# Reordering of the LN1 parameter loads against the weight loads on the sync queue, and finer interleaving of the gathered-row work through the PEER selection code on VectorE

A Trainium2 kernel in raw Bass, reviewed for correctness before it was run.

## The reference

~~~python
import math
import jax, jax.numpy as jnp
from jax import lax
import numpy as np
D_MODEL = 2048
BATCH = 1
SEQ = 512
DEPTH = 1
N_Q_HEADS = 32
N_KV_HEADS = 4
HEAD_DIM = 64
Q_PER_KV = N_Q_HEADS // N_KV_HEADS
WINDOW = 128
BLOCK = 128
ATTN_WIDTH = N_Q_HEADS * HEAD_DIM
KV_WIDTH = N_KV_HEADS * HEAD_DIM
CONV_WIDTH = D_MODEL
CONV_K = 3
N_BRANCHES = 2
Q_OFF = 0
K_OFF = Q_OFF + ATTN_WIDTH
V_OFF = K_OFF + KV_WIDTH
CB_OFF = V_OFF + KV_WIDTH
CC_OFF = CB_OFF + CONV_WIDTH
CH_OFF = CC_OFF + CONV_WIDTH
G_OFF = CH_OFF + CONV_WIDTH
IN_WIDTH = G_OFF + N_BRANCHES * D_MODEL
PEER_HEADS = 8
PEER_N_KEYS = 128
PEER_N_EXPERTS = PEER_N_KEYS * PEER_N_KEYS
PEER_TOPK = 16
PEER_QDIM = 256
PEER_HALF = PEER_QDIM // 2
PEER_CHUNK = 128
LN_EPS = 1e-5
ALPHA = (2.0 * DEPTH) ** 0.25
BETA = (8.0 * DEPTH) ** -0.25
kernel_name = "hybrid_swa_sink_shortconv_peer_deepnorm"
def layer_norm(x, g, b):
    xf = x.astype(jnp.float32)
    mu = jnp.mean(xf, axis=-1, keepdims=True)
    var = jnp.mean(jnp.square(xf - mu), axis=-1, keepdims=True)
    y = (xf - mu) * lax.rsqrt(var + LN_EPS) * g.astype(jnp.float32) + b.astype(jnp.float32)
    return y.astype(x.dtype)
def sliding_window_sink_attention(q, k, v, sinks):
    b_, s_ = q.shape[0], q.shape[1]
    nb = s_ // BLOCK
    qb = q.reshape(b_, nb, BLOCK, N_KV_HEADS, Q_PER_KV, HEAD_DIM)
    kb = k.reshape(b_, nb, BLOCK, N_KV_HEADS, HEAD_DIM)
    vb = v.reshape(b_, nb, BLOCK, N_KV_HEADS, HEAD_DIM)
    def with_prev(t):
        prev = jnp.pad(t, ((0, 0), (1, 0), (0, 0), (0, 0), (0, 0)))[:, :-1]
        return jnp.concatenate([prev, t], axis=2)
    kw = with_prev(kb)
    vw = with_prev(vb)
    scores = jnp.einsum('bnqhgd,bnkhd->bnhgqk', qb, kw).astype(jnp.float32) * (HEAD_DIM ** -0.5)
    qi = jnp.arange(BLOCK)[:, None]
    kj = jnp.arange(2 * BLOCK)[None, :]
    rel = BLOCK + qi - kj
    band = (rel >= 0) & (rel < WINDOW)
    kpos = jnp.arange(nb)[:, None] * BLOCK - BLOCK + kj
    mask = band[None] & (kpos >= 0)[:, None, :]
    scores = jnp.where(mask[None, :, None, None], scores, -jnp.inf)
    sink = sinks.astype(jnp.float32).reshape(N_KV_HEADS, Q_PER_KV)[None, None, :, :, None, None]
    m = jnp.maximum(jnp.max(scores, axis=-1, keepdims=True), sink)
    p = jnp.exp(scores - m)
    denom = jnp.sum(p, axis=-1, keepdims=True) + jnp.exp(sink - m)
    probs = (p / denom).astype(v.dtype)
    out = jnp.einsum('bnhgqk,bnkhd->bnqhgd', probs, vw)
    return out.reshape(b_, s_, ATTN_WIDTH)
def causal_short_conv(u, w):
    return lax.conv_general_dilated(
        u, w[:, None, :].astype(u.dtype), window_strides=(1,), padding=[(CONV_K - 1, 0)],
        dimension_numbers=('NWC', 'WIO', 'NWC'), feature_group_count=u.shape[-1])
def peer_ffn(x, w_q, sub_keys, u_tab, v_tab):
    b_, s_, d_ = x.shape
    t_ = b_ * s_
    xt = x.reshape(t_, d_)
    q = (xt @ w_q).reshape(t_, PEER_HEADS, 2, PEER_HALF)
    s = jnp.einsum('thpc,hpnc->thpn', q, sub_keys).astype(jnp.float32)
    top_s, top_i = lax.top_k(s, PEER_TOPK)
    cand_s = top_s[:, :, 0, :, None] + top_s[:, :, 1, None, :]
    cand_i = top_i[:, :, 0, :, None] * PEER_N_KEYS + top_i[:, :, 1, None, :]
    cand_s = cand_s.reshape(t_, PEER_HEADS, PEER_TOPK * PEER_TOPK)
    cand_i = cand_i.reshape(t_, PEER_HEADS, PEER_TOPK * PEER_TOPK)
    best_s, best_pos = lax.top_k(cand_s, PEER_TOPK)
    expert = jnp.take_along_axis(cand_i, best_pos, axis=-1)
    gate = jax.nn.softmax(best_s, axis=-1)
    nc = t_ // PEER_CHUNK
    def per_block(args):
        xc, ec, gc = args
        u = jnp.take(u_tab, ec, axis=0)
        act = jax.nn.gelu(jnp.einsum('cd,chkd->chk', xc, u).astype(jnp.float32), approximate=False)
        wgt = (gc * act).astype(xc.dtype)
        v = jnp.take(v_tab, ec, axis=0)
        return jnp.einsum('chk,chkd->cd', wgt, v)
    y = lax.map(per_block, (xt.reshape(nc, PEER_CHUNK, d_),
                            expert.reshape(nc, PEER_CHUNK, PEER_HEADS, PEER_TOPK),
                            gate.reshape(nc, PEER_CHUNK, PEER_HEADS, PEER_TOPK)))
    return y.reshape(b_, s_, d_)
def setup_inputs(seed: int = 0) -> dict:
    key = jax.random.key(seed)
    ks = jax.random.split(key, 17)
    f32 = jnp.float32
    nrm = lambda k, shape, scale: jax.random.normal(k, shape, f32) * scale
    x = jax.random.normal(ks[0], (BATCH, SEQ, D_MODEL), f32)
    w_in = nrm(ks[1], (DEPTH, D_MODEL, IN_WIDTH), D_MODEL ** -0.5)
    b_gate = nrm(ks[2], (DEPTH, N_BRANCHES * D_MODEL), 0.02)
    sinks = nrm(ks[3], (DEPTH, N_Q_HEADS), 0.5)
    conv_w = nrm(ks[4], (DEPTH, CONV_K, CONV_WIDTH), CONV_K ** -0.5)
    w_attn_out = nrm(ks[5], (DEPTH, ATTN_WIDTH, D_MODEL), ATTN_WIDTH ** -0.5)
    w_conv_out = nrm(ks[6], (DEPTH, CONV_WIDTH, D_MODEL), CONV_WIDTH ** -0.5)
    w_o = nrm(ks[7], (DEPTH, D_MODEL, D_MODEL), BETA * D_MODEL ** -0.5)
    ln1_g = 1.0 + nrm(ks[8], (DEPTH, D_MODEL), 0.02)
    ln1_b = nrm(ks[9], (DEPTH, D_MODEL), 0.02)
    peer_w_q = nrm(ks[10], (DEPTH, D_MODEL, PEER_HEADS * PEER_QDIM), D_MODEL ** -0.5)
    peer_sub_keys = nrm(ks[11], (DEPTH, PEER_HEADS, 2, PEER_N_KEYS, PEER_HALF), PEER_HALF ** -0.5)
    peer_u = nrm(ks[12], (DEPTH, PEER_N_EXPERTS, D_MODEL), D_MODEL ** -0.5)
    peer_v = nrm(ks[13], (DEPTH, PEER_N_EXPERTS, D_MODEL), BETA)
    ln2_g = 1.0 + nrm(ks[14], (DEPTH, D_MODEL), 0.02)
    ln2_b = nrm(ks[15], (DEPTH, D_MODEL), 0.02)
    return {"x": x, "w_in": w_in, "b_gate": b_gate, "sinks": sinks, "conv_w": conv_w,
            "w_attn_out": w_attn_out, "w_conv_out": w_conv_out, "w_o": w_o,
            "ln1_g": ln1_g, "ln1_b": ln1_b, "peer_w_q": peer_w_q, "peer_sub_keys": peer_sub_keys,
            "peer_u": peer_u, "peer_v": peer_v, "ln2_g": ln2_g, "ln2_b": ln2_b}
def reference(x, w_in, b_gate, sinks, conv_w, w_attn_out, w_conv_out, w_o, ln1_g, ln1_b,
              peer_w_q, peer_sub_keys, peer_u, peer_v, ln2_g, ln2_b):
    b_, s_ = x.shape[0], x.shape[1]
    h = x
    for l in range(DEPTH):
        z = h @ w_in[l]
        q = z[..., Q_OFF:K_OFF].reshape(b_, s_, N_Q_HEADS, HEAD_DIM)
        k = z[..., K_OFF:V_OFF].reshape(b_, s_, N_KV_HEADS, HEAD_DIM)
        v = z[..., V_OFF:CB_OFF].reshape(b_, s_, N_KV_HEADS, HEAD_DIM)
        cb = z[..., CB_OFF:CC_OFF]
        cc = z[..., CC_OFF:CH_OFF]
        ch = z[..., CH_OFF:G_OFF]
        gates = jax.nn.sigmoid((z[..., G_OFF:] + b_gate[l]).astype(jnp.float32)).astype(h.dtype)
        attn = sliding_window_sink_attention(q, k, v, sinks[l]) @ w_attn_out[l]
        conv = (cb * causal_short_conv(cc * ch, conv_w[l])) @ w_conv_out[l]
        merged = gates[..., :D_MODEL] * attn + gates[..., D_MODEL:] * conv
        mixed = merged @ w_o[l]
        h = layer_norm(ALPHA * h + mixed, ln1_g[l], ln1_b[l])
        ffn = peer_ffn(h, peer_w_q[l], peer_sub_keys[l], peer_u[l], peer_v[l])
        h = layer_norm(ALPHA * h + ffn, ln2_g[l], ln2_b[l])
    return h
_drawn_inputs = setup_inputs
def setup_inputs(seed=0):
    import zlib
    import numpy as np
    out = dict(_drawn_inputs(seed))
    spreads = {}
    factors = {'b_gate': 4.781, 'sinks': 8.0, 'ln2_g': 2.788, 'ln2_b': 2.75}
    for name, (base, spread) in spreads.items():
        noise = np.random.default_rng([zlib.crc32(name.encode()), seed]).standard_normal(out[name].shape)
        drawn = base * np.exp(spread * noise) if base else spread * noise
        out[name] = __import__('jax').numpy.asarray(drawn.astype(out[name].dtype))
    for name, factor in factors.items():
        out[name] = (out[name] * factor).astype(out[name].dtype)
    return out
~~~

## The kernel before

This version passed the check below.

Parts that the change does not touch are left out, as marked.

~~~python
import concourse.bass as bass
from concourse import mybir
from contextlib import ExitStack
F32 = mybir.dt.float32
F32R = mybir.dt.float32r
U32 = mybir.dt.uint32
ALU = mybir.AluOpType
ACT = mybir.ActivationFunctionType
AX = mybir.AxisListType
P = 128
D = 2048
SEQ = 512
HALF = 256
TILES = HALF // P
HALVES = SEQ // HALF
KT = D // P
HD = 64
HEADS = 32
KV_HEADS = 4
EPS = 1e-5
ALPHA = 2.0 ** 0.25
NEG = -1e30
LOWEST = -3.4e38
UC = 256
K_OFF = HEADS * HD
V_OFF = K_OFF + KV_HEADS * HD
CB_OFF = V_OFF + KV_HEADS * HD
CC_OFF = CB_OFF + D
CH_OFF = CC_OFF + D
G_OFF = CH_OFF + D
ORDER = (0, 2, 1, 3)
U_K = 0
U_V = 2
U_Q = 3
U_GA = 11
U_CONV = 27
U_GC = 51
U_OUT = 67
U_PQ = 75
UNITS = 83
PH = 8
NK = 128
TOPK = 16
SLOTS = PH * TOPK
ROWS = 2 * SLOTS
RING = 4
OVERLAP = True
START = 32
def build(nc, x, w_in, b_gate, sinks, conv_w, w_attn_out, w_conv_out, w_o, ln1_g, ln1_b,
          peer_w_q, peer_sub_keys, peer_u, peer_v, ln2_g, ln2_b, out):
    ctx = ExitStack()
    with ctx:
        def sb(name, shape, dt=F32):
            return ctx.enter_context(nc.sbuf_tensor(name, shape, dt))
# ... lines 55 to 59 left out
        def sem(name):
            return ctx.enter_context(nc.semaphore(name))
# ... lines 62 to 113 left out
        def by_k(n):
            return n == U_V or U_OUT <= n < U_PQ
        def unit_half(n, c):
            if by_k(n):
# ... lines 118 to 144 left out
        subk = mflat[:, 0:2048].rearrange("p (g c) -> p g c", g=2 * PH)
        ln1 = aT[:, :, :].rearrange("p k t -> p (k t)").rearrange("p (a d) -> p a d", a=2)
        h1 = cT[:, :, :].rearrange("p k t -> p (k t)").rearrange("p (t d) -> p t d", t=TILES)
        hs = [h0[:, :, :], h1]
        dense_ps = [ctx.enter_context(nc.psum_tensor(f"dense_ps{i}", [P, 2, HALF], F32)) for i in range(4)]
        score_ps = [ctx.enter_context(nc.psum_tensor(f"score_ps{i}", [P, 2, 2 * P], F32)) for i in range(2)]
        oT_ps = ctx.enter_context(nc.psum_tensor("oT_ps", [P, 2 * P], F32))
        o_ps = ctx.enter_context(nc.psum_tensor("o_ps", [P, 4, HD], F32))
# ... lines 153 to 164 left out
        xres_in = sem("xres_in")
        ln1_in = sem("ln1_in")
        masks_ok = sem("masks_ok")
        const_ok = sem("const_ok")
# ... lines 169 to 172 left out
        tr_done = sem("tr_done")
        dense_ready = sem("dense_ready")
        dense_out = sem("dense_out")
        kv_shift = sem("kv_shift")
# ... lines 177 to 215 left out
        CONV_STEPS = (9, 7)
# ... lines 217 to 224 left out
        out_v = out.rearrange("b (t p) d -> p (b t) d", p=P)
        u_tab = peer_u.rearrange("l e d -> (l e) d")
        v_tab = peer_v.rearrange("l e d -> (l e) d")
        @block.sync
        def _(sp):
            sp.dma_start(h0[:, :, :], x_v[:, 0:TILES, :]).then_inc(x_in, 16)
            sp.dma_start(vecs_in[0:32, :], b_gate.rearrange("l (c p) -> (l c) p", p=P)).then_inc(small_in, 16)
            sp.dma_start(vecs_in[32:80, :], conv_w.rearrange("l w (c p) -> (l w c) p", p=P)).then_inc(small_in, 16)
            sp.dma_start(sink[:, :], sinks[0, :].partition_broadcast(P)).then_inc(small_in, 16)
            sp.dma_start(subk, peer_sub_keys.rearrange("l h a n c -> n (l h a) c")).then_inc(small_in, 16)
            def load(n, slot, src, col, b):
                if b:
                    sp.wait_ge(dense_ready, n - 1)
                else:
                    sp.wait_ge(w_lo_ready, n * 2 - 2)
                sp.sem_inc(went_on, 1)
                sp.dma_start(wbuf[slot][:, :, :], src[:, :, bass.ds(col, UC)]).then_inc(w_ready[slot], 16)
            for b in range(HALVES):
                n0 = UNITS * b
                if b:
                    sp.wait_ge(dense_ready, U_OUT)
                    sp.dma_start(h1, x_v[:, TILES:2 * TILES, :]).then_inc(x_in, 16)
                    sp.wait_ge(dense_ready, UNITS)
                    sp.dma_start(ln2[:, 0, :], ln2_g[0, :].partition_broadcast(P)).then_inc(ln2_in, 16)
                    sp.dma_start(ln2[:, 1, :], ln2_b[0, :].partition_broadcast(P)).then_inc(ln2_in, 16)
                for u in range(2):
                    n = n0 + U_K + u
                    if n >= 2:
                        sp.wait_ge(dense_ready, n - 1)
                    for c in range(2):
                        for twice in range(2):
                            col = K_OFF + (2 * u + c) * HD
                            sp.dma_start(wbuf[n % 2][:, :, c * P + twice * HD:c * P + (twice + 1) * HD],
                                         w_in_v[:, :, col:col + HD]).then_inc(k_ready[u], 16)
                load(n0 + U_V, (n0 + U_V) % 2, w_in_v, V_OFF, b)
                with sp.Fori(0, 4) as i:
                    for c in range(2):
                        n = n0 + U_Q + c
                        load(n + 2 * i, n % 2, w_in_v, i * (2 * UC) + c * UC, b)
                with sp.Fori(0, 8) as i:
                    for c, (src, col) in enumerate(((w_in_v, G_OFF), (wa_v, 0))):
                        n = n0 + U_GA + c
                        load(n + 2 * i, n % 2, src, i * UC + col, b)
                with sp.Fori(0, 4) as i:
                    for c in range(6):
                        n = n0 + U_CONV + c
                        load(n + 6 * i, n % 2, w_in_v, i * (2 * UC) + (CB_OFF + (c % 3) * D + (c // 3) * UC), b)
                with sp.Fori(0, 8) as i:
                    for c, (src, col) in enumerate(((w_in_v, G_OFF + D), (wc_v, 0))):
                        n = n0 + U_GC + c
                        load(n + 2 * i, n % 2, src, i * UC + col, b)
                sp.wait_ge(dense_ready, n0 + U_OUT)
                sp.dma_start(ln1[:, 0, :], ln1_g[0, :].partition_broadcast(P)).then_inc(ln1_in, 16)
                sp.dma_start(ln1[:, 1, :], ln1_b[0, :].partition_broadcast(P)).then_inc(ln1_in, 16)
                if b:
                    sp.dma_start(h1, x_v[:, TILES:2 * TILES, :]).then_inc(xres_in, 16)
                for base, src in ((U_OUT, wo_v), (U_PQ, wq_v)):
                    with sp.Fori(0, 4) as i:
                        for c in range(2):
                            n = n0 + base + c
                            load(n + 2 * i, n % 2, src, i * (2 * UC) + c * UC, b)
        @block.gpsimd
        def _(pool):
            pool.memset(ident[:, :], 0.0).then_inc(masks_ok, 1)
            pool.memset(mask[:, :, :], 0.0).then_inc(masks_ok, 1)
            pool.iota(iota[:, :], [[1, TOPK]], base=0, channel_multiplier=0,
                      allow_small_or_imprecise_dtypes=True).then_inc(masks_ok, 1)
            pool.wait_ge(masks_ok, 3)
            pool.affine_select(out=ident[:, :], in_=ident[:, :], compare_op=ALU.not_equal, fill=1.0,
                               base=0, pattern=[[-1, P]], channel_multiplier=1).then_inc(masks_ok, 1)
            pool.affine_select(out=mask[:, :, :], in_=mask[:, :, :], compare_op=ALU.is_gt, fill=NEG,
                               base=0, pattern=[[0, 2], [1, 2 * P]], channel_multiplier=-1).then_inc(masks_ok, 1)
            pool.wait_ge(masks_ok, 5)
            pool.affine_select(out=mask[:, :, :], in_=mask[:, :, :], compare_op=ALU.is_ge, fill=NEG,
                               base=P, pattern=[[0, 2], [-1, 2 * P]], channel_multiplier=1).then_inc(masks_ok, 1)
            pool.wait_ge(masks_ok, 6)
            pool.memset(mask[:, 0, 0:P], NEG).then_inc(masks_ok, 1)
            for q in range(2 * U_PQ + 3, 2 * UNITS):
                n, c = q // 2, q % 2
                pool.wait_ge(w_hi_ready, q + 1)
                pool.wait_ge(w_lo_ready, q)
                nc.gpsimd.tensor_tensor(w_lo[c][:, :, :], unit_half(n, c), w_hi[c][:, :, :].bitcast(F32), ALU.subtract
                                        ).then_inc(w_lo_ready, 1)
            for t in range(HALVES * TILES):
                b = t // TILES
                pool.wait_ge(expert_ready, t + 1)
                for part, tab in ((0, u_tab), (1, v_tab)):
                    row0 = t * ROWS + part * SLOTS
                    with pool.Fori(0, 4) as i:
                        for c in range(2):
                            pool.wait_ge(row_used, 32 * i + (row0 - 16 + 16 * c + START))
                            nc.gpsimd.tensor_copy(cols[:, c, :], expert[:, b, t % TILES, bass.ds(i * 32 + 16 * c, 16)]
                                                  ).then_inc(cols_ready, 1)
                            pool.wait_ge(cols_ready, 2 * i + (row0 // 16 + c + 1))
                            for j in range(16):
                                g = row0 + 16 * c + j
                                pool.wait_ge(row_used, 32 * i + (g - RING + 1 + START))
                                pool.sem_inc(went_on, 1)
                                pool.indirect_dma_start(
                                    out=row[j % RING][:, :], out_offset=None, in_=tab[:, :],
                                    in_offset=bass.IndirectOffsetOnAxis(ap=cols[:, c, j:j + 1], axis=0),
                                ).then_inc(row_in[j % RING], 16)
        @block.scalar
        def _(act):
            def move_setup():
                act.wait_ge(setup_ready, 1)
                act.activation(vecs[:, :], oT_ps[:, 0:80], ACT.Copy).then_inc(setup_done, 1)
                for q in range(4):
                    act.wait_ge(setup_ready, 2 + q)
                    act.activation(skT[:, 4 * q:4 * q + 4, :].rearrange("p g n -> p (g n)"),
                                   dense_ps[q][:, :, :].rearrange("p c t -> p (c t)"), ACT.Copy).then_inc(setup_done, 1)
            def move_transposes(call):
                for r in range(8):
# ... lines 338 to 340 left out
            def split_hi(n, c, per=0, i=0):
# ... lines 342 to 349 left out
                if n and c == 1:
                    act.wait_ge(dense_ready, per * i + n)
                act.activation(part_of(n, w_hi[c]), unit_half(n, c), ACT.Copy).then_inc(w_hi_ready, 1)
            def peer_tile(t, stage_of):
# ... lines 354 to 365 left out
            for b in range(HALVES):
# ... lines 367 to 373 left out
                if b:
                    act.wait_ge(dense_ready, n0 + 1)
                    act.activation(kT[:, :, 0:P], kT[:, :, HALF:HALF + P], ACT.Copy).then_inc(kv_shift, 1)
                    act.activation(v[:, 0, :], v[:, TILES, :], ACT.Copy).then_inc(kv_shift, 1)
# ... lines 378 to 380 left out
                for u in range(2):
                    n = n0 + U_K + u
                    if first:
                        split_hi(n + 1, 0)
                    act.wait_ge(dense_ready, n + 1)
                    act.activation(kT[:, 2 * u:2 * u + 2, P:P + HALF], dense_ps[n % 4][:, :, :], ACT.Copy
                                   ).then_inc(dense_out, 1)
# ... lines 388 to 390 left out
                if first:
                    split_hi(n + 1, 0)
                act.wait_ge(dense_ready, n + 1)
                act.activation(v[:, 1:1 + TILES, :], dense_ps[n % 4][:, :, :], ACT.Copy).then_inc(dense_out, 1)
                if first:
# ... lines 396 to 403 left out
                with act.Fori(0, 2) as i:
                    for u in range(4):
                        n = n0 + U_Q + u
                        if u % 2 == 0:
                            act.activation(keys[:, u // 2, :],
                                           kT[:, bass.ds(2 * i + u // 2, 1), :].rearrange("p o k -> p (o k)"),
                                           ACT.Copy).then_inc(keys_ready, 1)
                        act.wait_ge(dense_ready, 4 * i + (n + 1))
                        act.activation(stage[n % 4][:, :, :], dense_ps[n % 4][:, :, :], ACT.Copy).then_inc(dense_out, 1)
                        for t in range(TILES):
# ... lines 414 to 431 left out
                def split_m_hi(r):
                    act.activation(act_hi[:, 2 * r:2 * r + 2, :], mT[:, 2 * r:2 * r + 2, :], ACT.Copy).then_inc(m_hi, 1)
                def gate_units(base, group, bias, i, ahead=True):
                    for c in range(4):
                        n = n0 + base + c
                        act.wait_ge(dense_ready, 4 * i + (n + 1))
                        act.wait_ge(gate_step, group(c // 2, i))
                        if c % 2 == 0:
# ... lines 440 to 457 left out
                with act.Fori(0, 2) as i:
                    for c in range(12):
                        n = n0 + U_CONV + c
                        act.wait_ge(dense_ready, 12 * i + (n + 1))
                        act.wait_ge(conv_step, 4 * CONV_STEPS[b] * i + (conv0[b] + CONV_STEPS[b] * ((c - 4) // 3 + 1) + START))
                        act.activation(stage[n % 4][:, :, :], dense_ps[n % 4][:, :, :], ACT.Copy).then_inc(dense_out, 1)
# ... lines 464 to 476 left out
                if first:
                    split_m_hi(7)
                    split_hi(U_OUT + 1, 0)
                for part in range(2):
                    for c in range(4):
                        n = n0 + U_OUT + 4 * part + c
                        act.wait_ge(dense_ready, n + 1)
                        act.wait_ge(out_step, 8 * b + 4 * part + c - 3 + START)
                        act.activation(stage[n % 4][:, :, :], dense_ps[n % 4][:, :, :], ACT.Copy).then_inc(dense_out, 1)
# ... lines 486 to 494 left out
                def query_units(i, part=0):
                    for c in range(4):
                        n = n0 + U_PQ + 4 * part + c
                        act.wait_ge(dense_ready, 4 * i + (n + 1))
                        act.activation(stage[n % 4][:, :, :], dense_ps[n % 4][:, :, :], ACT.Copy).then_inc(dense_out, 1)
                        if first:
# ... lines 501 to 524 left out
        def _(pe):
# ... lines 526 to 562 left out
            def half_T(n, src, c, per=0, i=0, k0=0, k1=KT):
# ... lines 564 to 573 left out
                if k1 == KT:
                    if c:
                        last.then_inc(dense_ready, 1)
                    elif n < UNITS:
                        last.then_inc(half_used, 1)
# ... lines 579 to 582 left out
            def unit_tokens(n, src, per=0, i=0):
                begin(n, per, i)
                if n < UNITS:
                    for c in range(2):
                        pe.wait_ge(w_lo_ready, (2 * per) * i + (2 * n + c + 1))
                        for t in range(TILES):
                            tok = slice(t * P, (t + 1) * P)
                            for k in range(c * KT // 2, (c + 1) * KT // 2):
                                last = passes(dense_ps[n % 4][:, t, :],
# ... lines 592 to 594 left out
                                              opens=t == 0, closes=t == TILES - 1)
                        last.then_inc(dense_ready if c else half_used, 1)
                    return
                for t in range(TILES):
                    for k in range(KT):
                        last = nc.tensor.matmul(dense_ps[n % 4][:, t, :], src[:, k, t * P:(t + 1) * P],
                                                wbuf[n % 2][:, k, :], start=(k == 0), stop=(k == KT - 1))
                last.then_inc(dense_ready, 1)
            for b in range(HALVES):
                n0 = UNITS * b
# ... lines 605 to 691 left out
                with pe.Fori(0, 2) as i:
                    for c in range(4):
                        unit_tokens(n0 + U_OUT + c, acts if not b else mT, 4, i)
                transposes(2 * b + 1, hs[b])
                pe.wait_ge(tr_done, 16 * b + 16)
# ... lines 697 to 711 left out
        def _(dve):
            V = nc.vector
            class Rows:
                def __init__(self, on, t, part, per, i, base=0):
                    self.on, self.t, self.part, self.per, self.i, self.at = on, t, part, per, i, base
                def use(self, count):
                    if not self.on:
                        return
# ... lines 720 to 781 left out
            for b in range(HALVES):
# ... lines 783 to 788 left out
                else:
                    Rows(rows_on, 0, 0, 0, 0).use(16)
                with dve.Fori(0, 2) as i:
                    rows = Rows(rows_on, 0, 0, 56, i, base=16)
                    for u in range(4):
                        for t in range(TILES):
                            s = 16 * b + 2 * u + t
                            for at, h in enumerate(ORDER):
# ... lines 797 to 799 left out
                                V.tensor_tensor_reduce(out=sm[:, h, :], in0=score_ps[at // 2][:, at % 2, :],
                                                       in1=mask[:, 1 if b or t else 0, :], scale=-(HD ** -0.5),
                                                       scalar=3.0e38, op0=ALU.add, op1=ALU.min,
                                                       accum_out=nmax[:, h:h + 1]).then_inc(masked, 1)
                                rows.use(1)
                            dve.wait_ge(masked, 32 * i + (4 * (s + 1) + START))
                            heads = bass.ds(16 * i + 4 * u, 4)
# ... lines 807 to 813 left out
                            if first:
                                split_lo(2 * (UNITS * b + U_Q + u + 1) + t + 1, 4, i)
                            rows.use(2)
                            dve.wait_ge(rden_ready, 8 * i + (s + 1))
                            dve.wait_ge(o_ready, 8 * i + (s + 1))
                            dve.wait_ge(oT_ready, 8 * i + (s + START))
                            V.tensor_tensor(attn.rearrange("p (h d) -> p h d", h=4),
                                            o_ps[:, :, :],
                                            rden[:, :].unsqueeze(2).to_broadcast([P, 4, HD]), ALU.mult
                                            ).then_inc(attn_ready, 1)
                            rows.use(1)
                            if first:
                                to = (slice(None), bass.ds(8 * i + 2 * u, 2), slice(t * P, (t + 1) * P))
# ... lines 827 to 831 left out
                with dve.Fori(0, 4) as i:
                    rows = Rows(rows_on, 0, 1, 12, i)
                    for g in range(2):
                        n = UNITS * b + U_GA + 2 * g
                        if first:
                            split_lo(2 * n + 3, 4, i)
                            split_lo(2 * n + 4, 4, i)
                        rows.use(3)
                        dve.wait_ge(dense_out, 4 * i + (n + 2))
                        V.tensor_tensor(mT[:, bass.ds(4 * i + 2 * g, 2), :], stage[n % 4][:, :, :],
                                        stage[(n + 1) % 4][:, :, :], ALU.mult).then_inc(gate_step, 1)
                        rows.use(3)
                        if first:
                            split_lo(2 * n + 5, 4, i)
                            split_lo(2 * n + 6, 4, i)
                cs = CONV_STEPS[b]
                with dve.Fori(0, 2) as i:
                    rows = Rows(rows_on, 0, 1, 40, i, base=48)
                    for c in range(4):
                        n = UNITS * b + U_CONV + 3 * c
# ... lines 852 to 863 left out
                        V.tensor_tensor(uconv[:, :, 2:2 + HALF], sC[:, :, :], sH[:, :, :], ALU.mult
                                        ).then_inc(conv_step, 1)
                        rows.use(4)
                        step(2)
                        dve.sem_inc(went_on, 1)
# ... lines 869 to 891 left out
                        else:
                            V.tensor_tensor(cT[:, ch, :], sC[:, :, :], sB[:, :, :], ALU.mult).then_inc(conv_step, 1)
                        rows.use(6)
                if rows_on:
                    finish_tile(0)
# ... lines 897 to 901 left out
                def conv_gates(i, part=0):
                    rows = Rows(rows_on, 1, 0, 32, i)
                    for g in range(2):
                        n = UNITS * b + U_GC + 12 * part + 2 * g
                        if first:
# ... lines 907 to 910 left out
                            split_lo(2 * n + 4, 4, i)
                        rows.use(8)
                        dve.wait_ge(dense_out, 4 * i + (n + 2))
                        V.tensor_tensor(stage[n % 4][:, :, :], stage[n % 4][:, :, :],
# ... lines 915 to 917 left out
                        V.tensor_tensor(to, to, stage[n % 4][:, :, :], ALU.add).then_inc(gate_step, 1)
                        rows.use(8)
                        if first:
                            split_lo(2 * n + 5, 4, i)
                            if not (part and g):
                                split_lo(2 * n + 6, 4, i)
                if first:
# ... lines 925 to 927 left out
                    split_m_lo(7)
                    split_lo(2 * (U_OUT + 1))
                else:
                    with dve.Fori(0, 4) as i:
# ... lines 932 to 936 left out
                def add_out(i, part=0):
                    rows = Rows(rows_on, 1, 1, 28, i)
                    for c in range(4):
                        n = UNITS * b + U_OUT + 4 * part + c
                        to = hs[b][:, :, bass.ds(i * (4 * UC) + (4 * part + c) * UC, UC)]
                        dve.wait_ge(dense_out, 4 * i + (n + 1))
                        V.scalar_tensor_tensor(out=to, in0=to, scalar=ALPHA, in1=stage[n % 4][:, :, :],
                                               op0=ALU.mult, op1=ALU.add).then_inc(out_step, 1)
                        rows.use(7)
                        if c % 2:
                            dve.wait_ge(out_step, 4 * i + (8 * b + 4 * part + c + 1 + START))
                            dve.sem_inc(went_on, 1)
                            for t in range(TILES):
                                V.bn_stats(bst[:, t, bass.ds(2 * i + (2 * part + c // 2), 1), :]
                                           .rearrange("p o s -> p (o s)"),
                                           hs[b][:, t, bass.ds(i * (4 * UC) + (4 * part + c - 1) * UC, 2 * UC)]
                                           ).then_inc(stats_step, 1)
                        if first:
                            split_lo(2 * n + 3)
                            if 4 * part + c < 7:
                                split_lo(2 * n + 4)
                if first:
                    add_out(0)
                    add_out(0, 1)
                else:
                    with dve.Fori(0, 2) as i:
                        add_out(i)
                ln_rows = Rows(rows_on, 1, 1, 0, 0, base=56)
                for t in range(TILES):
                    dve.wait_ge(stats_step, 10 * b + 8)
                    V.bn_aggr(mv[:, t, :], bst[:, t, :, :].rearrange("p c s -> p (c s)")).then_inc(stats_step, 1)
                ln_rows.use(1)
                dve.wait_ge(sd_ready, b + 1)
                V.reciprocal(rstd[:, :], sd[:, :]).then_inc(ln_step, 1)
                dve.wait_ge(ln_step, 5 * b + 1)
                dve.wait_ge(ln1_in, 32 * (b + 1))
                for c in range(2):
                    part_c = slice(c * (D // 2), (c + 1) * (D // 2))
                    for t in range(TILES):
                        V.scalar_tensor_tensor(out=hs[b][:, t, part_c], in0=hs[b][:, t, part_c], scalar=mv[:, t, 0:1],
                                               in1=ln1[:, 0, part_c], op0=ALU.subtract, op1=ALU.mult
                                               ).then_inc(ln_step, 1)
                    ln_rows.use(1)
                    for t in range(TILES):
                        dve.wait_ge(ln_step, 5 * b + 2 + 2 * c + t)
                        V.scalar_tensor_tensor(out=hs[b][:, t, part_c], in0=hs[b][:, t, part_c], scalar=rstd[:, t:t + 1],
                                               in1=ln1[:, 1, part_c], op0=ALU.mult, op1=ALU.add).then_inc(h_ready, 1)
                    ln_rows.use(1)
                ln_rows.use(3)
                if first:
                    split_transposes(1)
                    split_lo(2 * (U_PQ + 1))
                def pick(i, part=0):
                    rows = Rows(rows_on, 1, 1, 24, i, base=SLOTS // 2)
                    for c in range(4):
                        n = UNITS * b + U_PQ + 4 * part + c
                        f = 12 * (8 * b + 4 * part + c)
                        sc = ks[:, c % 2, :, :, :]
                        both = [(t, a) for t in range(TILES) for a in range(2)]
                        def step(k):
                            dve.wait_ge(pick_step, 48 * i + (f + k + START))
                            dve.sem_inc(went_on, 1)
                        rows.use(3)
                        dve.wait_ge(ks_out, 4 * i + (8 * b + 4 * part + c + 1 + START))
                        dve.sem_inc(went_on, 1)
                        for t, a in both:
                            last = V.max(tops[:, t, a, 0:8], sc[:, t, a, :])
                        last.then_inc(pick_step, 1)
                        step(1)
                        for t, a in both:
                            V.max_index(topi[:, t, a, 0:8], tops[:, t, a, 0:8], sc[:, t, a, :])
                        for t, a in both:
                            last = V.match_replace(ksw[:, t, a, :], tops[:, t, a, 0:8], sc[:, t, a, :], LOWEST)
                        last.then_inc(pick_step, 1)
                        step(2)
                        for t, a in both:
                            last = V.max(tops[:, t, a, 8:16], ksw[:, t, a, :])
                        last.then_inc(pick_step, 1)
                        step(3)
                        for t, a in both:
                            last = V.max_index(topi[:, t, a, 8:16], tops[:, t, a, 8:16], ksw[:, t, a, :])
                        last.then_inc(pick_step, 1)
                        for t in range(TILES):
                            last = V.tensor_tensor(cand[:, t, :].rearrange("p (a b) -> p a b", a=TOPK),
                                                   tops[:, t, 0, :].unsqueeze(2).to_broadcast([P, TOPK, TOPK]),
                                                   tops[:, t, 1, :].unsqueeze(1).to_broadcast([P, TOPK, TOPK]), ALU.add)
                        last.then_inc(pick_step, 1)
                        rows.use(3)
                        step(5)
                        for t in range(TILES):
                            last = V.max(bests[:, t, 0:8], cand[:, t, :])
                        last.then_inc(pick_step, 1)
                        step(6)
                        for t in range(TILES):
                            V.max_index(bestp[:, t, 0:8], bests[:, t, 0:8], cand[:, t, :])
                        for t in range(TILES):
                            last = V.match_replace(candw[:, t, :], bests[:, t, 0:8], cand[:, t, :], LOWEST)
                        last.then_inc(pick_step, 1)
                        step(7)
                        for t in range(TILES):
                            last = V.max(bests[:, t, 8:16], candw[:, t, :])
                        last.then_inc(pick_step, 1)
                        step(8)
                        for t in range(TILES):
                            last = V.max_index(bestp[:, t, 8:16], bests[:, t, 8:16], candw[:, t, :])
                        last.then_inc(pick_step, 1)
                        V.tensor_copy(best[:, :, bass.ds(4 * i + (4 * part + c), 1), :].rearrange("p t o k -> p (t o) k"), bests
                                      ).then_inc(pick_step, 1)
                        step(9)
                        V.tensor_scalar(posab[:, :, 0, :], bestp, 4, None, ALU.logical_shift_right)
                        V.tensor_scalar(posab[:, :, 1, :], bestp, 15, None, ALU.bitwise_and).then_inc(pick_step, 1)
                        step(11)
                        fo = found[:, :, bass.ds(4 * i + (4 * part + c), 1), :].rearrange("p t o k -> p (t o) k")
                        V.tensor_copy(fo[:, :, 0:32], posab.rearrange("p t a k -> p t (a k)"))
                        V.tensor_copy(fo[:, :, 32:64], topi.rearrange("p t a k -> p t (a k)")).then_inc(pick_step, 1)
                        step(12)
                if first:
                    pick(0)
                    pick(0, 1)
                else:
                    with dve.Fori(0, 2) as i:
                        pick(i)
                f = 14 * b
                V.tensor_tensor(gate[:, b, :, :].rearrange("p t (h k) -> p (t h) k", h=PH),
                                best[:, :, :, :].rearrange("p t h k -> p (t h) k"),
                                best[:, :, :, 0:1].rearrange("p t h k -> p (t h) k").to_broadcast([P, TILES * PH, TOPK]),
                                ALU.subtract).then_inc(gather_step, 1)
                k = 1
                rows = Rows(rows_on, 1, 1, 0, 0, base=SLOTS - 16)
                for t in range(TILES):
                    for a, key in ((0, key0), (1, key1)):
                        pos = found[:, t, :, a * TOPK:(a + 1) * TOPK].unsqueeze(3).to_broadcast([P, PH, TOPK, TOPK])
                        num = found[:, t, :, (2 + a) * TOPK:(3 + a) * TOPK].unsqueeze(2).to_broadcast([P, PH, TOPK, TOPK])
                        if k > 1:
                            dve.wait_ge(gather_step, f + k)
                        V.tensor_tensor(onehot, pos, iota[:, :].unsqueeze(1).unsqueeze(1).to_broadcast([P, PH, TOPK, TOPK]),
                                        ALU.is_equal).then_inc(gather_step, 1)
                        k += 1
                        dve.wait_ge(gather_step, f + k)
                        V.tensor_tensor(onehot, onehot, num, ALU.mult).then_inc(gather_step, 1)
                        k += 1
                        dve.wait_ge(gather_step, f + k)
                        V.tensor_reduce(key.rearrange("p (h k) -> p h k", h=PH), onehot, AX.X, ALU.add
                                        ).then_inc(gather_step, 1)
                        k += 1
                        rows.use(4)
                    dve.wait_ge(gather_step, f + k)
                    V.scalar_tensor_tensor(out=expert[:, b, t, :], in0=key0, scalar=float(NK), in1=key1,
                                           op0=ALU.mult, op1=ALU.add).then_inc(expert_ready, 1)
                dve.wait_ge(gexp_ready, b + 1)
                gv = gate[:, b, :, :].rearrange("p t (h k) -> p (t h) k", h=PH)
                V.tensor_reduce(gsum[:, :, :].rearrange("p t h -> p (t h)"), gv, AX.X, ALU.add).then_inc(gather_step, 1)
                dve.wait_ge(gather_step, f + 14)
                V.reciprocal(grec[:, :, :], gsum[:, :, :]).then_inc(gate_norm, 1)
                dve.wait_ge(gate_norm, 2 * b + 1)
                V.tensor_tensor(gv, gv, grec[:, :, :].rearrange("p t h -> p (t h)").unsqueeze(2)
                                .to_broadcast([P, TILES * PH, TOPK]), ALU.mult).then_inc(gate_norm, 1)
                dve.wait_ge(gate_norm, 2 * b + 2)
                if rows_on:
                    finish_tile(1)
                if not OVERLAP or b == 1:
                    for t in range(b * TILES, (b + 1) * TILES):
                        for part in range(2):
                            if part:
                                weigh(t)
                            with dve.Fori(0, 8) as i:
                                Rows(True, t, part, 16, i).use(16)
                        finish_tile(t)
_OUTS = [((1, SEQ, D), 'float32')]
_INS = ["x", "w_in", "b_gate", "sinks", "conv_w", "w_attn_out", "w_conv_out", "w_o", "ln1_g", "ln1_b",
        "peer_w_q", "peer_sub_keys", "peer_u", "peer_v", "ln2_g", "ln2_b"]
def kernel(**inputs):
    import numpy as _np
    import concourse.bacc as _bacc
    from concourse import mybir as _mybir
    from concourse.bass_utils import run_bass_kernel_spmd as _run
    nc = _bacc.Bacc("TRN2", target_bir_lowering=False, num_devices=1)
    arrays, args = {}, []
    for name in _INS:
        a = _np.ascontiguousarray(inputs[name])
        arrays[f"in_{name}_dram"] = a
        args.append(nc.dram_tensor(f"in_{name}_dram", a.shape, _mybir.dt.from_np(a.dtype), kind="ExternalInput").ap())
    for i, (shape, dtype) in enumerate(_OUTS):
        dt = _mybir.dt.from_np(_np.dtype(dtype))
        args.append(nc.dram_tensor(f"out_{i}_dram", shape, dt, kind="ExternalOutput").ap())
    build(nc, *args)
    r = _run(nc, [arrays], core_ids=[0])
    return r.results[0]["out_0_dram"]
~~~

## The change

The output-projection weight loads should no longer queue behind the two broadcast loads of the LN1 gain and bias, nor, in the first half, behind a wait for the last gate unit. The LN1 loads are therefore issued after the eight `U_OUT` weight loads and still ahead of the layer norm that reads them. On VectorE, the row-accumulation work of the overlapped tile is spread in smaller groups over `pick` and the one-hot lookup, filling the stalls between dependent steps while the row totals stay the same.

~~~diff
--- before.py
+++ after.py
@@ -272,18 +272,20 @@
                 with sp.Fori(0, 8) as i:
                     for c, (src, col) in enumerate(((w_in_v, G_OFF + D), (wc_v, 0))):
                         n = n0 + U_GC + c
                         load(n + 2 * i, n % 2, src, i * UC + col, b)
-                sp.wait_ge(dense_ready, n0 + U_OUT)
-                sp.dma_start(ln1[:, 0, :], ln1_g[0, :].partition_broadcast(P)).then_inc(ln1_in, 16)
-                sp.dma_start(ln1[:, 1, :], ln1_b[0, :].partition_broadcast(P)).then_inc(ln1_in, 16)
                 if b:
+                    sp.wait_ge(dense_ready, n0 + U_OUT)
                     sp.dma_start(h1, x_v[:, TILES:2 * TILES, :]).then_inc(xres_in, 16)
                 for base, src in ((U_OUT, wo_v), (U_PQ, wq_v)):
                     with sp.Fori(0, 4) as i:
                         for c in range(2):
                             n = n0 + base + c
                             load(n + 2 * i, n % 2, src, i * (2 * UC) + c * UC, b)
+                    if base == U_OUT:
+                        sp.wait_ge(dense_ready, n0 + U_OUT)
+                        sp.dma_start(ln1[:, 0, :], ln1_g[0, :].partition_broadcast(P)).then_inc(ln1_in, 16)
+                        sp.dma_start(ln1[:, 1, :], ln1_b[0, :].partition_broadcast(P)).then_inc(ln1_in, 16)
         @block.gpsimd
         def _(pool):
             pool.memset(ident[:, :], 0.0).then_inc(masks_ok, 1)
             pool.memset(mask[:, :, :], 0.0).then_inc(masks_ok, 1)
@@ -995,9 +997,9 @@
                         both = [(t, a) for t in range(TILES) for a in range(2)]
                         def step(k):
                             dve.wait_ge(pick_step, 48 * i + (f + k + START))
                             dve.sem_inc(went_on, 1)
-                        rows.use(3)
+                        rows.use(2)
                         dve.wait_ge(ks_out, 4 * i + (8 * b + 4 * part + c + 1 + START))
                         dve.sem_inc(went_on, 1)
                         for t, a in both:
                             last = V.max(tops[:, t, a, 0:8], sc[:, t, a, :])
@@ -1007,8 +1009,9 @@
                             V.max_index(topi[:, t, a, 0:8], tops[:, t, a, 0:8], sc[:, t, a, :])
                         for t, a in both:
                             last = V.match_replace(ksw[:, t, a, :], tops[:, t, a, 0:8], sc[:, t, a, :], LOWEST)
                         last.then_inc(pick_step, 1)
+                        rows.use(2)
                         step(2)
                         for t, a in both:
                             last = V.max(tops[:, t, a, 8:16], ksw[:, t, a, :])
                         last.then_inc(pick_step, 1)
@@ -1020,9 +1023,9 @@
                             last = V.tensor_tensor(cand[:, t, :].rearrange("p (a b) -> p a b", a=TOPK),
                                                    tops[:, t, 0, :].unsqueeze(2).to_broadcast([P, TOPK, TOPK]),
                                                    tops[:, t, 1, :].unsqueeze(1).to_broadcast([P, TOPK, TOPK]), ALU.add)
                         last.then_inc(pick_step, 1)
-                        rows.use(3)
+                        rows.use(2)
                         step(5)
                         for t in range(TILES):
                             last = V.max(bests[:, t, 0:8], cand[:, t, :])
                         last.then_inc(pick_step, 1)
@@ -1071,16 +1074,17 @@
                             dve.wait_ge(gather_step, f + k)
                         V.tensor_tensor(onehot, pos, iota[:, :].unsqueeze(1).unsqueeze(1).to_broadcast([P, PH, TOPK, TOPK]),
                                         ALU.is_equal).then_inc(gather_step, 1)
                         k += 1
+                        rows.use(2)
                         dve.wait_ge(gather_step, f + k)
                         V.tensor_tensor(onehot, onehot, num, ALU.mult).then_inc(gather_step, 1)
                         k += 1
                         dve.wait_ge(gather_step, f + k)
                         V.tensor_reduce(key.rearrange("p (h k) -> p h k", h=PH), onehot, AX.X, ALU.add
                                         ).then_inc(gather_step, 1)
                         k += 1
-                        rows.use(4)
+                        rows.use(2)
                     dve.wait_ge(gather_step, f + k)
                     V.scalar_tensor_tensor(out=expert[:, b, t, :], in0=key0, scalar=float(NK), in1=key1,
                                            op0=ALU.mult, op1=ALU.add).then_inc(expert_ready, 1)
                 dve.wait_ge(gexp_ready, b + 1)
~~~

## The check

The check is the build for the chip, then a run in the instruction-level simulator with its race detector on. The run must end, and the outputs must be finite and agree with the reference within bounds. The ways it can end:

A. it passes
B. a data race: two accesses to the same memory (SBUF, PSUM or DRAM) that nothing orders, a PSUM bank conflict among them
C. a semaphore race: a wait that different increments can meet, or an increment or clear that is not ordered with a wait and can change what the wait sees
D. deadlock or hang: instructions wait on each other for ever, whether the build finds the cycle, the simulator stops, or the run times out
E. NaN or inf turns up in an output or on the way
F. wrong values: finite, but they differ from the reference by more than the check allows
G. a read of memory that was never written or still holds another tile's data, or an access out of bounds
H. the build refuses the kernel: no space, an operand or instruction that the hardware rules do not allow, or a check of the builder such as low-precision accumulation
I. the chip stops the program with an error

## The review, before the run

**LN1 buffer (`ln1`, an alias of `aT`).** Its earlier users finish before `dense_ready` reaches `n0 + U_OUT`. The moved DMAs keep `sp.wait_ge(dense_ready, n0 + U_OUT)` directly in front of them, so they are only issued later under the same guard. The reader still waits `ln1_in >= 32 * (b + 1)`, and each half still adds 2 × 16. The second half's pair is issued after `dense_ready >= 156`, well past the first half's wait, so no increment can meet the wrong wait.

**Deadlock through the later LN1 load, first half.**
- The last `U_OUT` load is n = 74 and needs `w_lo_ready >= 146`. That means q = 145, which `add_out` splits at n = 71 (`split_lo(2 * n + 3)`), before any LN1 read.
- `add_out` itself needs unit 75: `split_lo(150)` is reached at n = 73. Load 75 now sits behind the LN1 loads, but those wait only for `dense_ready >= 67`, which needs nothing from unit 75.
- Load 75 then waits `w_lo_ready >= 148`, i.e. q = 147, split at n = 72. No cycle.

**Deadlock, second half.** Load 157 waits `dense_ready >= 156`. The following wait for 150 is already met. PE reaches those units through `stage` and `add_out`, neither of which needs LN1.

**The wait removed before the first half's `U_OUT` loads.** This place deserves the least trust, because some split could have been ordered only through it.
- Load 67 goes to `wbuf[1]`, last used by unit 65. It waits `w_lo_ready >= 132`, so both halves of unit 65 are split. This is the rule every other first-half load after the K units obeys.
- In the first half PE works from the split `w_hi` and `w_lo`, not from `wbuf`.
- Overwriting `w_hi[1]` is guarded in `split_hi` by `act.wait_ge(dense_ready, per * i + n)`. The first half has its own `half_used` signal from PE. Part of that code is not shown, but the same function serves every unit, including the other move into a `by_k` unit at n = 2, which never had an extra SP wait.
- The order of `w_ready` increments per slot is unchanged.

**`h1` residual load, second half.** It keeps its own `wait_ge(dense_ready, n0 + U_OUT)` under `if b:`, so `cT` is not overwritten while the conv projection reads it.

**Row counts.** `pick` had 3 + 3 per head and now has 2 + 2 + 2 = 6. Four heads give 24, matching `Rows(rows_on, 1, 1, 24, i, base=SLOTS // 2)`. Two trips cover rows 64 to 111. The lookup does 2 + 2 in each of four passes, 16 rows from base 112 to 127. `ln_rows` still ends at 64. The total seen by the `row_used` waits on GpSimd and the ring position modulo 4 are unchanged.

**New positions of `rows.use`.**
- One is after `match_replace` and before `step(2)`; `pick_step` counts do not move.
- The other is between `ALU.is_equal` and `ALU.mult`, while `onehot` is live. It would be wrong only if a part-1 row step wrote over `onehot`. Part 1 accumulates tile 1's result across all four lookup passes, which already wrote `onehot` repeatedly, so the accumulator cannot alias it. A per-row scratch alias remains a small unseen risk.
- With `rows_on` false the calls return at once. The selection code's own `step` and `gather_step` waits must therefore already cover its hazards, so no hazard depended on a moved call.

**Row pipeline liveness.** Tile 1's row gathers depend only on its `expert_ready` and on `row_used`, not on the pick or lookup running around them.

**Numerics and shapes.** Rows are consumed in the same order, so the sums match the earlier version. No shape, dtype or access pattern changes.

Chances: A 92%, B 3%, C 1%, D 2%, E 0.3%, F 1%, G 0.3%, H 0.3%, I 0.1%.

Forecast: A.

## The result

The version passed the check.

## Which parts matter

Each of these was run through the same check:

- the change without its part at lines 276 to 280 (from `sp.wait_ge(dense_ready, n0 + U_OUT)`) of the kernel before: failed with a data race ("RaceCondition: Single-core race (core 0) / READ(aT) without proper synchronization with prior op WRITE(aT) that updates ln1_in to 112, but this READ only waited on ln1_in >= 96. The prior op is SDMA packets on HWDGE queue of SP (qSPDynamicHW) engines 0,1,2,3,4,5,6,7,8,9,10,11,12,13,14,15 (#185 on engine 0). / Prior Instruction I-542 :  SP DMACopy wait:S[dense_ready]>=150 out=[dt.float32@aT_set:[[4096, 128], [1, 2048]]] in=[dt.float32@in_ln1_g_dram_set:[[0, 128], [1, 2048]]] queue=qSPDynamicHW mode=Copy oob_is_err=True cce_op=AluOpType.bypass single_packe")
- the change without its part at lines 286 to 286 (from `@block.gpsimd`) of the kernel before: deadlocked ("DeadlockException: Deadlock detected! / simulate(): machine quiescent with 57 timeline(s) still parked — deadlock: /   core 0 I-11860: parked on SemWait { wait: SyncWait { sync_type: semaphore, id: 115, ant_name: Some("ln1_in"), wait_mode: sem_ge_imm, wait_value: Some(32), wait_reg: None }, receive_overhead_ns: 7 }")
- the change without its part at lines 999 to 999 (from `rows.use(3)`) of the kernel before: failed with a data race ("RaceCondition: Single-core race (core 0) / READ(row0) without proper synchronization with prior op WRITE(row0) that updates row_in0 to 1920, but this READ only waited on row_in0 >= 1904. The prior op is SDMA packets on SWDGE queue 0 (qPoolDynamic) engines 0,1,2,3,4,5,6,7,8,9,10,11,12,13,14,15 (#476 on engine 0). / Prior Instruction I-1631 :  PL DMACopy out=[dt.float32@row0_set:[[2048, 128], [1, 2048]]] in=[dt.float32@in_peer_v_dram_set:[[2048, 16384], [1, 2048]], dt.uint32@cols_set+28:[[32, 128], [1, 1]], R[Pool_last_index_1629]] queue=qPoolDynamic mode=")

## Why

**LN1 loads: moved, not duplicated.** `ln1` is a view of `aT`. The new place keeps `sp.wait_ge(dense_ready, n0 + U_OUT)` directly before the two DMAs. Each half still adds 2 × 16 to `ln1_in`, and VectorE still waits `dve.wait_ge(ln1_in, 32 * (b + 1))`, which is 32 and then 64.

Two runs bracket this. With only the insertion left out, no load remains, and the machine stops parked on `ln1_in` with `wait_value: Some(32)`, the first half's wait. With only the removal left out, each half issues four loads. The third one of the second half brings the count to 64 + 48 = 112, the value the race report names, and its `dense_ready` wait of 150 is 83 + 67. In that variant the literal wait for 64 can be met by the first half's four loads alone. The report says the read had waited for 96; the printed code does not explain that figure.

**No cycle from the later place.** On the sync queue the first half's LN1 loads now follow load 74.
- Load 74 waits for `w_lo_ready` at 146. Its last split, q = 145, is made in `add_out` at n = 71 by `split_lo(2 * n + 3)`.
- Load 75 follows the LN1 loads on the queue. `add_out` needs it for `split_lo(150)` at n = 73.
- The LN1 loads ask only for `dense_ready` at 67, so they need nothing from unit 75.
- VectorE reaches its `ln1_in` wait after `add_out`.

Placing the LN1 loads behind the `U_PQ` loads instead would have risked a cycle: the loads from n = 78 wait for a `w_lo_ready` count (154 for n = 78) that includes a split VectorE makes only after the layer norm (q = 152, from `split_lo(2 * (U_PQ + 1))`). That placement was not run.

**Removed wait before the first half's output weights.** `load` itself waits `sp.wait_ge(w_lo_ready, n * 2 - 2)`. For n = 67 this is 132, so both halves of unit 65, the last user of that `wbuf` slot, have been split. The first-half PE code printed in `unit_tokens` waits on `w_lo_ready` for its operands. The full version passed with this wait gone; no run isolates it.

**`h1` reload.** Its wait moved under `if b:`, directly before the DMA, so `cT` is still guarded.

**Row counts.** `pick` states 24 rows per trip: four heads of 2 + 2 + 2 = 6, as before with 3 + 3. Two trips cover rows 64 to 111. The lookup takes 4 × (2 + 2), rows 112 to 127.

The run with the first call left at `rows.use(3)` shows what one row too many does. Each head then takes 7, so trip 0 takes 28 and reaches row 91, while trip 1 starts its numbering at 64 + 24 = 88.
- For tile 1, part 1, `row0` on GpSimd is 256 + 128 = 384, so row 88 is gather 472. That is fill 119 of ring slot 0, or 119 × 16 = 1904.
- By then slot 0 is due gather 476, fill 120, or 1920.

These are exactly the two values in the report. The gather's `cols_set+28` also fits row 92 = 2 × 32 + 28. The read accepts a fill one generation old while the next is landing.

**`rows.use(2)` inside the one-hot step.** It runs while `onehot` is live. The pass shows that the row work does not disturb it. The `Rows` body is left out, so its wait formula is inferred from these numbers.

**Not settled.** Leaving out any of the other `rows.use` edits alone was not run, and nothing shows whether the version is faster.

## On a chip

No chip run is shown, and the pass says nothing of speed there. The Trainium skill's DMA page says an intermediate semaphore count does not prove that data has landed and that DMAs do not complete in FIFO order; the code waits for the full 32 or 64 of all `ln1_in` loads issued so far, so that rule is met by the printed lines. How the finer row interleaving behaves under real DMA timing rests on nothing shown.

## The review in hindsight

The forecast of A was right. Two steps decided it.

The first was following the sync queue in order: "those wait only for `dense_ready >= 67`, which needs nothing from unit 75". That rules out the first-half cycle through unit 75 that the move could have created, with the right split numbers.

The second was adding up the rows: "now has 2 + 2 + 2 = 6. Four heads give 24, matching `Rows(rows_on, 1, 1, 24, i, base=SLOTS // 2)`". The run with one row too many per head shows that this sum carries the version. The review only stated that the totals match; it did not say that a mismatch would show up as a read of a ring slot one fill too early at the second trip.

It named the removed wait before the first half's output weights as the place deserving least trust. The argument from `w_lo_ready >= 132` is sound, but the left-out runs pin down the LN1 pair count and the row total in `pick`, and none of them isolates that wait.

## What to carry to other kernels

When a DMA with a cumulative semaphore is moved, check that the old issue is gone and the new one present exactly once: a missing pair here deadlocked the reader, and a doubled pair raced with it. Then walk the issuing queue in order to see that nothing now ahead of a load depends on that load. When ring consumption is spread over new places in a loop, add up the rows per trip and compare with the stride the loop uses for its numbering, since one extra row per head made the second trip wait for an old fill.
